# A change to a kernel

A Trainium2 kernel in Tile for eight cores. Each change is traced through the code before it is run; then its result is given, and at the end why.

## The inputs

From the reference program:

~~~python
D_MODEL = 1024
BATCH = 1
SEQ = 512
DEPTH = 2
CHUNK = 64
MEM_LEN = 256
POOL_GROUPS = 4
POOL_WINDOWS = (2, 4, 8, 16)
POOL_WIDTH = D_MODEL // 2
POOL_GC = POOL_WIDTH // POOL_GROUPS
N_HEADS = 8
HEAD_DIM = 64
ATTN_WIDTH = N_HEADS * HEAD_DIM
IDX_HEADS = 8
IDX_DIM = 64
TOPK_MAX = 256
Q_BLOCK = 128
ATTN_SCALE = HEAD_DIM ** -0.5
IDX_W_SCALE = (IDX_DIM ** -0.5) * (IDX_HEADS ** -0.5)
MEM_HEADS = 4
MEM_HEAD_DIM = 128
MEM_WIDTH = MEM_HEADS * MEM_HEAD_DIM
MEM_SCALE = MEM_HEAD_DIM ** -0.5
N_BRANCH = 3
REL_BUCKETS = 32
REL_MAX_DIST = 1024
EPS = 1e-6
NEG = -1e30
IN_SPLITS = (POOL_WIDTH, POOL_WIDTH,
             ATTN_WIDTH, ATTN_WIDTH, ATTN_WIDTH, ATTN_WIDTH,
             IDX_HEADS * IDX_DIM, IDX_DIM, IDX_HEADS,
             MEM_WIDTH, MEM_WIDTH,
             N_BRANCH * D_MODEL)
IN_COLS = sum(IN_SPLITS)
kernel_name = "hybrid_pool_dsa_mem_gated_trunk"
_drawn_inputs = setup_float32
def setup_float32(seed: int = 0) -> dict:
    key = jax.random.key(0)
    ks = jax.random.split(key, 14)
    f32 = jnp.float32
    nrm = lambda k, shape, scale: jax.random.normal(k, shape, f32) * scale
    return {
        "x": nrm(ks[0], (BATCH, SEQ, D_MODEL), 1.0),
        "mem": nrm(ks[1], (BATCH, MEM_LEN, D_MODEL), 1.0),
        "norm_g": 1.0 + nrm(ks[2], (DEPTH, D_MODEL), 0.02),
        "w_in": nrm(ks[3], (DEPTH, D_MODEL, IN_COLS), D_MODEL ** -0.5),
        "pool_w": nrm(ks[4], (DEPTH, POOL_GROUPS, POOL_GC, POOL_GC), POOL_GC ** -0.5),
        "pool_scale": 1.0 + nrm(ks[5], (DEPTH, POOL_WIDTH), 0.02),
        "mem_norm_g": 1.0 + nrm(ks[6], (DEPTH, D_MODEL), 0.02),
        "w_mem_kv": nrm(ks[7], (DEPTH, D_MODEL, 2 * MEM_WIDTH), D_MODEL ** -0.5),
        "w_branch": nrm(ks[8], (DEPTH, N_BRANCH, POOL_WIDTH, D_MODEL), POOL_WIDTH ** -0.5),
        "w_out": nrm(ks[9], (DEPTH, D_MODEL, D_MODEL), D_MODEL ** -0.5),
        "rel_bias": nrm(ks[10], (REL_BUCKETS, N_HEADS), 0.5),
        "final_g": 1.0 + nrm(ks[11], (D_MODEL,), 0.02),
    }
def setup_float32(seed=0):
    import zlib
    import numpy as np
    out = dict(_drawn_inputs(seed))
    spreads = {}
    factors = {'norm_g': 3.569, 'pool_scale': 6.372, 'mem_norm_g': 8.0, 'final_g': 2.829}
    for name, (base, spread) in spreads.items():
        noise = np.random.default_rng([zlib.crc32(name.encode()), seed]).standard_normal(out[name].shape)
        drawn = base * np.exp(spread * noise) if base else spread * noise
        out[name] = __import__('jax').numpy.asarray(drawn.astype(out[name].dtype))
    for name, factor in factors.items():
        out[name] = (out[name] * factor).astype(out[name].dtype)
    return out
def setup_inputs():
    return {k: jnp.asarray(v).astype(jnp.bfloat16) for k, v in setup_float32(0).items()}
~~~

## The kernel

This version passes the check below.

~~~python
import math
from contextlib import ExitStack
import ml_dtypes
import numpy as np
import concourse.bass as bass
from concourse import mybir
AF = mybir.ActivationFunctionType
ALU = mybir.AluOpType
AX = mybir.AxisListType
BF = mybir.dt.bfloat16
FH = mybir.dt.float16
F32 = mybir.dt.float32
ALL = ("core_a", "core_b", "hbm")
WINDOWS = (2, 4, 8, 16)
EPS = 1e-6
NEG = -1e30
C_IQ, C_MQZ, C_G = 3072, 3656, 4680
F_PU, F_PZ, F_Q, F_K, F_V, F_Z = 0, 4, 8, 12, 16, 20
HALO = 16
WINDOW = 1200 * 1024
GROUPS = [list(range(8))]
def input_shard_spec():
    return {
        "x": (None, ALL, None),
    }
def _rel_bucket(rel):
    half, max_exact = 16, 8
    n = np.abs(rel)
    nf = np.maximum(n, 1).astype(np.float32)
    large = max_exact + (
        np.log(nf / np.float32(max_exact)) / np.float32(math.log(1024 / max_exact)) * np.float32(half - max_exact)
    ).astype(np.int32)
    large = np.minimum(large, half - 1)
    return np.where(rel > 0, half, 0) + np.where(n < max_exact, n, large)
def _constants():
    bf = ml_dtypes.bfloat16
    u = np.arange(576)
    onehot = np.zeros((8, 32, 576), np.float32)
    adm_idx = np.zeros((8, 2, 256), np.float32)
    bands = np.zeros((8, 64 + HALO, 4, 64), np.float32)
    for c in range(8):
        b = _rel_bucket(u - 63 - 64 * c)
        onehot[c, b, u] = 1.0
        key = np.arange(512)
        adm_idx[c] = np.where(key < 64 * (c + 1), -key * 1e-30, NEG).reshape(2, 256)
        src = np.arange(64 + HALO)[:, None] - HALO
        dst = np.arange(64)[None, :]
        for g, w in enumerate(WINDOWS):
            inside = (src <= dst) & (src > dst - w) & (src + 64 * c >= 0)
            bands[c, :, g] = inside / np.minimum(dst + 64 * c + 1, w) - (src == dst)
    i128 = np.eye(128, dtype=np.float32)
    i64 = np.eye(64, dtype=np.float32)
    rev = np.kron(np.eye(2), i64[::-1]).astype(np.float32)
    dup = np.zeros((128, 2, 128), np.float32)
    dup[:64, 0, :64] = dup[:64, 0, 64:] = i64
    dup[64:, 1, :64] = dup[64:, 1, 64:] = i64
    i2 = np.concatenate([i64, i64], 0)
    cbf = np.concatenate([i128, rev, dup.reshape(128, 256)], 1).astype(bf)
    blk = np.kron(np.eye(2), np.ones((64, 64)))
    cfh = np.concatenate([i128, i2, i128 * 0.5, i2 * 0.5, blk], 1).astype(np.float16)
    return (
        onehot.astype(bf),
        adm_idx,
        bands.astype(np.float16),
        cbf,
        cfh,
        np.roll(i128, 64, 0),
    )
def kernel(tc, ins, outs):
    nc = tc.nc
    pe, dve, act, pool, sp = nc.tensor, nc.vector, nc.scalar, nc.gpsimd, nc.sync
    x, mem, w_in = ins["x"], ins["mem"], ins["w_in"]
    out = outs[0]
    onehot_c, admidx_c, bands_c, cbf_c, cfh_c, swap32_c = [nc.inline_tensor(a, n) for a, n in zip(
        _constants(), ["c_onehot", "c_admidx", "c_bands", "c_bf", "c_fh", "c_swap32"])]
    tscr = nc.dram_tensor("t_scratch", [8, 576], BF)
    sync = mybir.DependencyInfo(mybir.DependencyClass.Sync, mybir.DependencyReason.DATA)
    with ExitStack() as es:
        es.enter_context(tc.manual_schedule())
        cst = es.enter_context(tc.sbuf_pool(name="cst", bufs=1))
        wp = es.enter_context(tc.sbuf_pool(name="wp", bufs=3))
        w1 = es.enter_context(tc.sbuf_pool(name="w1", bufs=1))
        wk = es.enter_context(tc.sbuf_pool(name="wk", bufs=1))
        tm = es.enter_context(tc.sbuf_pool(name="tm", bufs=2))
        pl = es.enter_context(tc.psum_pool(name="pl", bufs=4))
        pm = es.enter_context(tc.psum_pool(name="pm", bufs=4))
        def mm_ps(shape, dt=F32):
            return pm.tile(shape, dt, name="mm", tag="mm")
        s8 = lambda ap: ap.rearrange("p (s f) -> p s f", s=8)
        L2 = range(2)
        loads = []
        def ld(dst, src, eng=sp, after=None):
            i = eng.dma_start(out=dst, in_=src)
            size = mybir.dt.size(dst.dtype) * math.prod(dst.shape)
            out_bytes = size
            for earlier, earlier_size in reversed(loads):
                out_bytes += earlier_size
                if out_bytes > WINDOW:
                    tc.add_manual_dep(i.ins, earlier.ins.name, sync, reason="bounded queue of loads")
                    break
            if after is not None:
                tc.add_manual_dep(i.ins, after.ins.name, sync, reason="load gives way")
            loads.append((i, size))
        x_sb = wk.tile([64, 1024], BF, name="x_sb", tag="acc")
        sp.dma_start(out=x_sb[:], in_=x[0, :, :])
        cbf = cst.tile([128, 512], BF, name="cbf")
        act.preload_act_table(AF.Exp)
        sp.dma_start(out=cbf[:, 0:128], in_=cbf_c[:, 0:128])
        ident, rev, dupm = cbf[:, 0:128], cbf[:, 128:256], cbf[:, 256:512]
        grow = cst.tile([8, 128], BF, name="grow")
        sp.dma_start(out=grow[:], in_=ins["norm_g"][0, :].rearrange("(k p) -> k p", p=128))
        grow2 = cst.tile([40, 128], BF, name="grow2")
        act.dma_start(out=grow2[0:8, :], in_=ins["norm_g"][1, :].rearrange("(k p) -> k p", p=128))
        act.dma_start(out=grow2[8:16, :], in_=ins["final_g"][:].rearrange("(k p) -> k p", p=128))
        act.dma_start(out=grow2[16:32, :], in_=ins["mem_norm_g"][:, :].rearrange("l (k p) -> (l k) p", p=128))
        act.dma_start(out=grow2[32:40, :], in_=ins["pool_scale"][:, :].rearrange("l (g p) -> (l g) p", p=128))
        ones = cst.tile([128, 128], F32, name="ones")
        dve.memset(ones[:], 1.0)
        onec = cst.tile([128, 1], BF, name="onec")
        dve.memset(onec[:], 1.0)
        mhalf = cst.tile([128, 2], F32, name="mhalf")
        dve.memset(mhalf[:], -0.5)
        ik_all = [cst.tile([128, 8, 64], FH, name=f"ik_all{l}") for l in L2]
        h_all = [cst.tile([128, 8, 8, 64], FH, name=f"h_all{l}") for l in L2]
        lin = [cst.tile([128, 24, 80], FH, name=f"lin{l}") for l in L2]
        mqz = [cst.tile([128, 8, 64], FH, name=f"mqz{l}") for l in L2]
        mkv = [cst.tile([128, 8, 256], FH, name=f"mkv{l}") for l in L2]
        k_all = [cst.tile([128, 8, 4, 64], FH, name=f"k_all{l}") for l in L2]
        v_all = [cst.tile([128, 8, 512], FH, name=f"v_all{l}") for l in L2]
        g_all = [cst.tile([128, 8, 3, 64], FH, name=f"g_all{l}") for l in L2]
        o_all = cst.tile([128, 8, 512], BF, name="o_all")
        shared = [t[:] for l in L2 for t in (ik_all[l], h_all[l], lin[l], mqz[l], mkv[l], k_all[l], g_all[l])]
        shared += [v_all[l][0:64] for l in L2] + [o_all[:]]
        cc = es.enter_context(tc.collective(replica_groups=GROUPS, shared_outs=shared, sems=17))
        sems = list(cc.sems)
        def send(dst, src, a2a=False, pat=None):
            s = sems.pop(0)
            kw = dict(rearrange=pat) if a2a else dict(repeat=pat)
            n = cc.remote_dma_broadcast_einops(dst, src, remote_sem=s, **kw)
            cc.wait_inc(s, n, acquire=[dst])
        W = [dict() for _ in L2]
        def load_w(l, name, cols, c0, src=w_in, after=None):
            t = w1.tile([128, 8, cols], BF, name=f"w_{name}", tag=f"w_{name}")
            src = src[l, :, bass.ds(c0, cols)].rearrange("(k p) c -> p k c", p=128)
            n = 2 if cols == 128 else 4
            for i in range(n):
                r = slice(8 // n * i, 8 // n * (i + 1))
                ld(t[:, r], src[:, r], after=after if i == 0 else None)
            W[l][name] = t
        def load_lin(l):
            load_w(l, "lin", 384, pid * 384)
        def load_mqz(l, after=None):
            load_w(l, "mqz", 128, pid * 128 + C_MQZ, after=after)
        def load_g(l):
            load_w(l, "g", 384, pid * 384 + C_G)
        def load_mkv(l):
            load_w(l, "mkv", 128, pid * 128, ins["w_mem_kv"])
        def load_idx(l):
            t = w1.tile([128, 8, 584], BF, name="w_idx", tag="w_idx")
            src = w_in[l, :, C_IQ:C_IQ + 584].rearrange("(k p) c -> p k c", p=128)
            ld(t[:, :, 512:584], src[:, :, 512:584])
            for i in range(4):
                ld(t[:, 2 * i:2 * i + 2, 0:512], src[:, 2 * i:2 * i + 2, 0:512])
            W[l]["idx"] = t
        def load_br(l, bs):
            for b in bs:
                t = wp.tile([128, 4, 1024], BF, name=f"w_br{b}", tag="w_br")
                src = ins["w_branch"][l, b, :, :].rearrange("(k p) c -> p k c", p=128)
                for i in range(4):
                    ld(t[:, i], src[:, i])
                W[l][f"br{b}"] = t
        def load_out(l):
            t = w1.tile([128, 8, 1024], BF, name="w_out", tag="w_out")
            src = ins["w_out"][l, :, :].rearrange("(k p) c -> p k c", p=128)
            for i in range(8):
                ld(t[:, i], src[:, i])
            W[l]["out"] = t
        load_idx(0)
        pid = sp.partition_id()
        cfh = cst.tile([128, 512], FH, name="cfh")
        ident_h, i2, ident_half, i2_half, blk = cfh[:, 0:128], cfh[:, 128:192], cfh[:, 192:320], cfh[:, 320:384], cfh[:, 384:512]
        ld(cfh[:], cfh_c[:, :])
        am = cst.tile([128, 256], F32, name="am")
        for hf in range(2):
            ld(am[64 * hf:64 * hf + 64, :], admidx_c[bass.ds(pid, 1), hf, :].broadcast_to([64, 256]))
        load_lin(0)
        mem_sb = wk.tile([128, 2, 1024], BF, name="mem_sb", tag="gt")
        for b in range(2):
            ld(mem_sb[:, b], mem[0, 128 * b:128 * b + 128, :])
        relb = cst.tile([32, 8], BF, name="relb")
        ld(relb[:], ins["rel_bias"][:, :])
        oh = cst.tile([32, 576], BF, name="oh")
        ld(oh[:], onehot_c[bass.ds(pid, 1), :, :].rearrange("a p c -> (a p) c"))
        load_mqz(0)
        load_mkv(0)
        load_g(0)
        band = cst.tile([64 + HALO, 4, 64], FH, name="band")
        ld(band[:], bands_c[bass.ds(pid, 1), :, :, :].rearrange("a p b c -> (a p) b c"))
        pw = cst.tile([128, 8, 128], BF, name="pw")
        ld(pw[:], ins["pool_w"][:, :, :, :].rearrange("l g p c -> p (l g) c"))
        ld(cbf[:, 128:512], cbf_c[:, 128:512])
        swap32 = cst.tile([128, 128], F32, name="swap32")
        ld(swap32[:], swap32_c[:, :])
        tsb = cst.tile([8, 576], BF, name="tsb")
        bias = cst.tile([128, 4, 512], BF, name="bias")
        def load_bias():
            ld(tscr[:, :], tsb[:])
            load_br(0, (0,))
            for t in range(4):
                for h2 in range(2):
                    src = bass.AP(tscr, (2 * t + h2) * 576, [[1, 64], [1, 512]])
                    ld(bias[64 * h2:64 * h2 + 64, t, :], src)
        xT = cst.tile([128, 8, 64], F32, name="xT")
        xg = wk.tile([128, 8, 64], F32, name="xg")
        sq = wk.tile([128, 8, 64], BF, name="sq")
        ssq = cst.tile([64, 2], F32, name="ssq")
        g32 = cst.tile([128, 6, 8], F32, name="g32")
        ident32 = cst.tile([128, 128], F32, name="ident32")
        i64f = ident32[0:64, 0:64]
        iqbd = cst.tile([128, 4, 128], FH, name="iqbd")
        qbd = cst.tile([128, 4, 128], FH, name="qbd")
        lin_st = cst.tile([128, 8, 3, 80], FH, name="lin_st")
        pool.tensor_copy(ident32[:], ident)
        pool.memset(iqbd[:], 0.0)
        xps = pm.tile([128, 8, 64], BF, name="xps", tag="mm")
        for k in range(8):
            pe.transpose(xps[:, k, :], x_sb[:, 128 * k:128 * k + 128], ident[0:64, 0:64])
        gps = pm.tile([128, 48], BF, name="gps", tag="mm")
        pe.transpose(gps[:, 0:8], grow[:], ident[0:8, 0:8])
        j0 = wk.tile([64, 512], BF, name="j0", tag="cur0")
        j1 = wk.tile([64, 512], BF, name="j1", tag="cur1")
        act.activation(j0[:], x_sb[:, 0:512], AF.Square, accum_out=ssq[:, 0:1])
        dve.tensor_tensor_reduce(j1[:], x_sb[:, 512:1024], x_sb[:, 512:1024], 1.0, 0.0, ALU.mult, ALU.add, ssq[:, 1:2])
        act.copy(g32[:, 0], gps[:, 0:8])
        zb = cst.tile([128, 512], BF, name="zb")
        pool.memset(zb[:], 0.0)
        def warm(n):
            ps = mm_ps([128, 512])
            for _ in range(n):
                pe.matmul(ps[:], zb[:, 0:128], zb[:], start=True, stop=True)
        def rsq(ms):
            rs = tm.tile(list(ms.shape), F32, name="rs")
            pool.tensor_tensor(rs[:], ms[:], mhalf[0:ms.shape[0], 0:1], op=ALU.pow)
            return rs
        def spread(rs):
            dgr = tm.tile([64, 64], F32, name="dgr")
            dve.tensor_scalar(dgr[:], i64f, rs[:], None, ALU.mult)
            bc = mm_ps([128, 64])
            pe.matmul(bc[:], ones[0:64, :], dgr[:], start=True, stop=True)
            return bc
        def gain(gi, j):
            r = slice(4 * j, 4 * j + 4)
            pool.tensor_tensor(xg[:, r], xT[:, r], g32[:, gi, r].unsqueeze(2).broadcast_to([128, 4, 64]), op=ALU.mult)
        def scaled(bc):
            h = wk.tile([128, 8, 64], FH, name="h_own")
            for j in range(2):
                r = slice(4 * j, 4 * j + 4)
                dve.tensor_tensor(h[:, r], xg[:, r], bc[:].unsqueeze(1).broadcast_to([128, 4, 64]), op=ALU.mult)
            return h
        def memg(l, k):
            return o_all[:, 4 * l + k // 2, 256 * (k % 2):256 * (k % 2) + 256].bitcast(FH)
        mrs = cst.tile([128, 2], F32, name="mrs")
        mdg = cst.tile([128, 2, 128], FH, name="mdg")
        def mem_stats():
            for b in range(2):
                junk = wk.tile([128, 1024], BF, name="junk", tag="tmp")
                act.activation(junk[:], mem_sb[:, b, :], AF.Square, accum_out=mrs[:, b:b + 1])
            pool.tensor_scalar(mrs[:], mrs[:], 1.0 / 1024, EPS, ALU.mult, ALU.add)
            pool.tensor_tensor(mrs[:], mrs[:], mhalf[:], op=ALU.pow)
        def mem_diag():
            for b in range(2):
                dve.tensor_scalar(mdg[:, b, :], ident_h, mrs[:, b:b + 1], None, ALU.mult)
        def mem_turn(k2):
            ps = mm_ps([128, 2, 256])
            for i in range(2):
                for b in range(2):
                    k = 2 * k2 + i
                    pe.matmul(ps[:, i, 128 * b:128 * b + 128], mem_sb[:, b, 128 * k:128 * k + 128], mdg[:, b, :], start=True, stop=True)
            return ps
        def mem_gain(k2, ps):
            for l in L2:
                for i in range(2):
                    k = 2 * k2 + i
                    if k2 % 2 == 0:
                        act.mul(memg(l, k), ps[:, i, :], g32[:, 3 + l, k:k + 1])
                    else:
                        dve.tensor_scalar(memg(l, k), ps[:, i, :], g32[:, 3 + l, k:k + 1], None, ALU.mult)
        def mem_kv(l):
            ps = mm_ps([128, 256])
            for k in range(8):
                pe.matmul(ps[:], W[l]["mkv"][:, k, :], memg(l, k), start=k == 0, stop=k == 7)
            own = wk.tile([128, 256], FH, name="mkv_own")
            act.copy(own[:], ps[:])
            return own
        mvT = wk.tile([128, 4, 2, 128], FH, name="mvT")
        def mem_v(l):
            ps = pm.tile([128, 4, 2, 128], FH, name="mvp", tag="mm")
            for h in range(4):
                for mb in range(2):
                    pe.transpose(ps[:, h, mb, :], mkv[l][:, 4 + h, 128 * mb:128 * mb + 128], ident_h)
            act.copy(mvT[:, 0:2], ps[:, 0:2])
            act.copy(mvT[:, 2:4], ps[:, 2:4])
        def setup_bias():
            tps = mm_ps([8, 512])
            tps2 = mm_ps([8, 64])
            pe.matmul(tps[:], relb[:], oh[:, 0:512], start=True, stop=True)
            pe.matmul(tps2[:], relb[:], oh[:, 512:576], start=True, stop=True)
            act.copy(tsb[:, 0:512], tps[:])
            act.copy(tsb[:, 512:576], tps2[:])
        ms = tm.tile([64, 1], F32, name="ms")
        dve.tensor_tensor(ms[:], ssq[:, 0:1], ssq[:, 1:2], op=ALU.add)
        dve.tensor_scalar(ms[:], ms[:], 1.0 / 1024, EPS, ALU.mult, ALU.add)
        rs = rsq(ms)
        for k in range(8):
            if k % 2:
                act.mul(xg[:, k], xps[:, k], g32[:, 0, k:k + 1])
            else:
                dve.tensor_scalar(xg[:, k], xps[:, k], g32[:, 0, k:k + 1], None, ALU.mult)
        warm(5)
        bc = spread(rs)
        warm(1)
        h = scaled(bc)
        for l in L2:
            w = W[l]
            wi = w["idx"]
            ikp = mm_ps([128, 64])
            for hf in range(2):
                for k in range(8):
                    pe.matmul(ikp[64 * hf:64 * hf + 64, :], wi[:, k, 512:576], h[:, k, :], start=k == 0, stop=k == 7, tile_position=(0, 64 * hf))
            ik_own = wk.tile([128, 64], FH, name="ik_own")
            ik_done = act.copy(ik_own[:], ikp[:])
            send(ik_all[l][:], ik_own[:], pat="R p f -> S p R f")
            send(h_all[l][:], h[:], pat="R p k f -> S p R k f")
            if l == 1:
                send(mkv[1][:], own[:], pat="R p f -> S p R f")
                load_mqz(1, ik_done)
                load_g(1)
                load_br(1, (0, 2, 1))
            if l == 0:
                act.copy(xT[:], xps[:])
                pe.transpose(gps[:, 8:48], grow2[:], ident[0:40, 0:40])
                act.copy(g32[:, 1:6], gps[:, 8:48].rearrange("p (a k) -> p a k", a=5))
                pool.memset(qbd[:], 0.0)
                pool.memset(lin_st[:, 0, :, 0:HALO], 0.0)
            for j in range(2):
                iqp = mm_ps([128, 2, 64])
                for t in range(2):
                    for k in range(8):
                        pe.matmul(iqp[:, t, :], wi[:, k, 256 * j + 128 * t:256 * j + 128 * t + 128], h[:, k, :], start=k == 0, stop=k == 7)
                for hf in range(2):
                    q = slice(64 * hf, 64 * hf + 64)
                    dst = iqbd[q, 2 * j:2 * j + 2, q]
                    if j == 0:
                        act.mul(dst, iqp[q], 0.125)
                    else:
                        dve.tensor_scalar(dst, iqp[q], 0.125, None, ALU.mult)
            iwp = mm_ps([128, 8])
            for hf in range(2):
                for k in range(8):
                    pe.matmul(iwp[64 * hf:64 * hf + 64, :], h[:, k, :], wi[:, k, 576:584], start=k == 0, stop=k == 7, tile_position=(0, 64 * hf))
            iws = tm.tile([128, 4], F32, name="iws")
            for hf in range(2):
                dve.tensor_copy(iws[64 * hf:64 * hf + 64, :], iwp[64 * hf:64 * hf + 64, hf::2])
            D = wk.tile([128, 4, 64], FH, name="D")
            dve.tensor_tensor(D[:], i2.unsqueeze(1).broadcast_to([128, 4, 64]), iws[:].unsqueeze(2).broadcast_to([128, 4, 64]), op=ALU.mult)
            warm(1)
            R = wk.tile([128, 4, 512], FH, name="R", tag="R")
            sps = mm_ps([128, 256])
            for t in range(4):
                sp_ = pl.tile([128, 512], F32, name="lg", tag="lg")
                pe.matmul(sp_[:], iqbd[:, t, :], ik_all[l][:], start=True, stop=True)
                if t % 2:
                    act.activation(R[:, t, :], sp_[:], AF.Relu)
                else:
                    dve.tensor_scalar(R[:, t, :], sp_[:], 0.0, None, ALU.max)
            if l == 0:
                mem_stats()
            for t in range(4):
                for hf in range(2):
                    pe.matmul(sps[64 * hf:64 * hf + 64, :], D[:, t, :], R[:, t, 256 * hf:256 * hf + 256], start=t == 0, stop=t == 3, tile_position=(0, 64 * hf))
            S = wk.tile([128, 256], F32, name="S")
            dve.tensor_tensor(S[:], sps[:], am[:], op=ALU.add)
            top = wk.tile([128, 128], F32, name="top")
            state = [S, 0]
            def tk(n):
                for _ in range(n):
                    cur, r = state
                    if r == 16:
                        return
                    dve.max(top[:, 8 * r:8 * r + 8], cur[:])
                    if r < 15:
                        nxt = wk.tile([128, 256], F32, name=f"cur{r % 2}")
                        dve.match_replace(nxt[:], top[:, 8 * r:8 * r + 8], cur[:], -3e38)
                        cur = nxt
                    state[:] = [cur, r + 1]
            for i in range(3):
                ps = mm_ps([128, 512])
                for k in range(8):
                    pe.matmul(ps[:], w["lin"][:, k, 128 * i:128 * i + 128], h_all[l][:, :, k, :], start=k == 0, stop=k == 7)
                act.copy(lin_st[:, :, i, HALO:], s8(ps[:]))
                act.copy(lin_st[:, 1:8, i, 0:HALO], s8(ps[:])[:, 0:7, 64 - HALO:])
                if l == 0 and i == 1:
                    tk(2)
                    mem_diag()
                    mem_gain(0, mem_turn(0))
            send(lin[l][:].rearrange("p (r i) f -> p r i f", i=3), lin_st[:], a2a=True, pat="R p S i f -> S p R i f")
            if l == 0:
                setup_bias()
                load_bias()
                load_br(0, (2, 1))
                tk(1)
                mem_gain(1, mem_turn(1))
                tk(1)
                mem_gain(2, mem_turn(2))
                tk(1)
            ps = mm_ps([128, 512])
            for k in range(8):
                pe.matmul(ps[:], w["mqz"][:, k, :], h_all[l][:, :, k, :], start=k == 0, stop=k == 7)
            mqz_st = wk.tile([128, 512], FH, name="mqz_st")
            act.copy(mqz_st[:], ps[:])
            send(mqz[l][:], s8(mqz_st[:]), a2a=True, pat="R p S f -> S p R f")
            if l == 0:
                mem_gain(3, mem_turn(3))
                tk(1)
                own = mem_kv(0)
                send(mkv[0][:], own[:], pat="R p f -> S p R f")
            gt = wk.tile([128, 8, 3, 64], FH, name="gt", tag="gt")
            def gates(i):
                ps = mm_ps([128, 512])
                for k in range(8):
                    pe.matmul(ps[:], w["g"][:, k, 128 * i:128 * i + 128], h_all[l][:, :, k, :], start=k == 0, stop=k == 7)
                act.activation(gt[:, :, i, :], s8(ps[:]), AF.Tanh, scale=0.5)
            def own_tile(f):
                return lin[l][:, f:f + 4, HALO:]
            gates(0)
            send(k_all[l][:], own_tile(F_K), pat="R p t f -> S p R t f")
            vps = pm.tile([64, 4, 128], FH, name="vps", tag="mm")
            for t in range(4):
                pe.transpose(vps[:, t, :], lin[l][:, F_V + t, HALO:], ident_h)
            v_own = wk.tile([64, 512], FH, name="v_own")
            act.copy(v_own[:], vps[:].rearrange("p t f -> p (t f)"))
            send(v_all[l][0:64], v_own[:], pat="R p f -> S p R f")
            vmove = lambda: sp.dma_start(out=v_all[l][64:128, 0::2, :], in_=v_all[l][0:64, 1::2, :])
            utp = pm.tile([64 + HALO, 4, 128], FH, name="utp", tag="mm")
            for g in range(4):
                pe.transpose(utp[:, g, :], lin[l][:, F_PU + g, :], ident_h)
            u = wk.tile([64 + HALO, 4, 128], FH, name="u")
            act.copy(u[:], utp[:])
            for hf in range(2):
                q = slice(64 * hf, 64 * hf + 64)
                pool.tensor_scalar(qbd[q, :, 64 * hf:64 * hf + 64], lin[l][q, F_Q:F_Q + 4, HALO:], 0.125, None, ALU.mult)
            def tanh(src):
                th = tm.tile([128, 4, 64], F32, name="th")
                act.activation(th[:], src, AF.Tanh, scale=0.5)
                return th
            def silu2(th, src, nm):
                o = wk.tile([128, 4, 64], F32, name=nm)
                dve.scalar_tensor_tensor(o[:], th[:], 1.0, src, ALU.add, ALU.mult)
                return o
            gates(1)
            th_pz = tanh(own_tile(F_PZ))
            pps = mm_ps([128, 4, 64])
            for g in range(4):
                pe.matmul(pps[:, g, :], u[:, g, :], band[:, g, :], start=True, stop=True)
            pld = wk.tile([128, 4, 64], FH, name="pld")
            act.copy(pld[:], pps[:])
            mem_v(l)
            mlg = mm_ps([128, 2, 256])
            for t in range(2):
                for hf in range(2):
                    pe.matmul(mlg[64 * hf:64 * hf + 64, t, :], mqz[l][:, 2 * t + hf, :], mkv[l][:, 2 * t + hf, :], start=True, stop=True, tile_position=(0, 64 * hf))
            tk(14 - state[1])
            pzs = silu2(th_pz, own_tile(F_PZ), "pzs")
            pool.tensor_tensor(pzs[:], pzs[:], g32[:, 5, 4 * l:4 * l + 4].unsqueeze(2).broadcast_to([128, 4, 64]), op=ALU.mult)
            nmx = tm.tile([128, 2], F32, name="nmx")
            dve.tensor_reduce(nmx[:], mlg[:], axis=AX.X, op=ALU.max, negate=True)
            nms = tm.tile([128, 2], F32, name="nms")
            dve.tensor_scalar(nms[:], nmx[:], 128 ** -0.5, None, ALU.mult)
            mP = wk.tile([128, 2, 256], FH, name="mP")
            msum = tm.tile([128, 2], F32, name="msum")
            for t in range(2):
                act.activation(mP[:, t, :], mlg[:, t, :], AF.Exp, bias=nms[:, t:t + 1], scale=128 ** -0.5, accum_out=msum[:, t:t + 1])
            th_mz = tanh(mqz[l][:, 4:8, :])
            gates(2)
            tk(1)
            mri = tm.tile([128, 2], F32, name="mri")
            dve.reciprocal(mri[:], msum[:])
            mdiag = wk.tile([128, 2, 128], FH, name="mdiag")
            for t in range(2):
                dve.tensor_scalar(mdiag[:, t, :], ident_half, mri[:, t:t + 1], None, ALU.mult)
            send(g_all[l][:], gt[:], a2a=True, pat="R p S a f -> S p R a f")
            gall = g_all[l][:].rearrange("p r i f -> p (r i) f")
            tk(16)
            vmove()
            if l == 0:
                load_mkv(1)
                load_out(0)
                load_idx(1)
                load_lin(1)
            else:
                load_out(1)
            lgs = []
            for t in range(4):
                lg = pl.tile([128, 512], F32, name="lg", tag="lg")
                pe.matmul(lg[:], qbd[:, t, :], k_all[l][:, :, t, :], start=True, stop=False)
                lgs.append(lg)
            th_z = tanh(own_tile(F_Z))
            mzs = silu2(th_mz, mqz[l][:, 4:8, :], "mzs")
            mpt = mm_ps([128, 2, 2, 128])
            for t in range(2):
                for mb in range(2):
                    pe.matmul(mpt[:, t, mb, :], mP[:, t, 128 * mb:128 * mb + 128], mdiag[:, t, :], start=True, stop=True)
            mPT = wk.tile([128, 2, 2, 128], FH, name="mPT")
            act.copy(mPT[:], mpt[:])
            mxp = mm_ps([128, 4, 64])
            for g in range(4):
                pe.matmul(mxp[:, g, :], pw[:, 4 * l + g, :], pld[:, g, :], start=True, stop=True)
            tps = mm_ps([128, 128])
            pe.matmul(tps[:], swap32[:], top[:, ::-1], start=True, stop=True)
            for t in range(4):
                pe.matmul(lgs[t][:], rev, bias[:, t, :], start=False, stop=False)
            zs = silu2(th_z, own_tile(F_Z), "zs")
            tb = tm.tile([128, 128], F32, name="tb")
            thr = tm.tile([128, 1], F32, name="thr")
            dve.scalar_tensor_tensor(tb[:], top[:], 0.5 * NEG, tps[:], ALU.max, ALU.max)
            dve.tensor_reduce(thr[:], tb[:], axis=AX.X, op=ALU.min)
            M = wk.tile([128, 256], BF, name="M")
            dve.tensor_scalar(M[:], S[:], thr[:], NEG, ALU.is_lt, ALU.mult)
            yp = wk.tile([128, 4, 64], FH, name="yp")
            dve.scalar_tensor_tensor(yp[:], mxp[:], 0.5, pzs[:], ALU.mult, ALU.mult)
            for t in range(4):
                for hf in range(2):
                    pe.matmul(lgs[t][:, 256 * hf:256 * hf + 256], dupm[:, 128 * hf:128 * hf + 128], M[:], start=False, stop=hf == 1)
            myp = mm_ps([128, 4, 64])
            for hd in range(4):
                for mb in range(2):
                    pe.matmul(myp[:, hd, :], mvT[:, hd, mb, :], mPT[:, hd // 2, mb, 64 * (hd % 2):64 * (hd % 2) + 64], start=mb == 0, stop=mb == 1)
            ym = wk.tile([128, 4, 64], FH, name="ym")
            acc = wk.tile([128, 8, 64], F32, name="acc", tag="acc")
            def branch(b, y):
                ps = mm_ps([128, 8, 64])
                for oc in range(8):
                    for k in range(4):
                        pe.matmul(ps[:, oc, :], w[f"br{b}"][:, k, 128 * oc:128 * oc + 128], y[:, k, :], start=k == 0, stop=k == 3)
                return ps
            yT = wk.tile([128, 4, 64], FH, name="yT")
            zr = wk.tile([128, 4, 64], F32, name="zr")
            sm = tm.tile([128, 4], F32, name="sm")
            PTs, Ps = [None] * 4, [None] * 4
            tmp = wk.tile([128, 8, 64], F32, name="tmp", tag="tmp")
            def soft(t):
                ng = tm.tile([128, 1], F32, name="ng")
                dve.tensor_reduce(ng[:], lgs[t][:], axis=AX.X, op=ALU.max, negate=True)
                Ps[t] = tm.tile([128, 512], FH, name="P")
                act.activation(Ps[t][:], lgs[t][:], AF.Exp, bias=ng[:], accum_out=sm[:, t:t + 1])
            def turn(t, how):
                ptp = pm.tile([128, 4, 128], FH, name="ptp", tag="mm")
                for i in range(4):
                    pe.transpose(ptp[:, i, :], Ps[t][:, 128 * i:128 * i + 128], ident_h)
                PT = tm.tile([128, 4, 128], FH, name="PT")
                n = dict(act=4, dve=0, both=2)[how]
                if n:
                    act.copy(PT[:, 0:n], ptp[:, 0:n])
                if n < 4:
                    dve.tensor_copy(PT[:, n:4], ptp[:, n:4])
                PTs[t] = PT
            def sums(j):
                ri = tm.tile([128, 2], F32, name="ri")
                dve.reciprocal(ri[:], sm[:, 2 * j:2 * j + 2])
                ir = tm.tile([128, 2, 64], FH, name="ir")
                dve.tensor_tensor(ir[:], i2_half.unsqueeze(1).broadcast_to([128, 2, 64]), ri[:].unsqueeze(2).broadcast_to([128, 2, 64]), op=ALU.mult)
                return mm_ps([128, 2, 64]), ir
            def zscale(j, bcz):
                r = slice(2 * j, 2 * j + 2)
                dve.tensor_tensor(zr[:, r], zs[:, r], bcz[:], op=ALU.mult)
            def values(t):
                yps = mm_ps([128, 64])
                for hf in range(2):
                    for e in range(4):
                        pe.matmul(yps[64 * hf:64 * hf + 64, :], v_all[l][:, 2 * e, 128 * t + 64 * hf:128 * t + 64 * hf + 64], PTs[t][:, e, 64 * hf:64 * hf + 64], start=e == 0, stop=e == 3, tile_position=(0, 64 * hf))
                return yps
            def gated(t, yps):
                dve.tensor_tensor(yT[:, t, :], yps[:], zr[:, t, :], op=ALU.mult)
            ps0 = branch(0, yp)
            soft(0)
            soft(1)
            soft(2)
            dve.tensor_tensor(ym[:], myp[:], mzs[:], op=ALU.mult)
            soft(3)
            bz = sums(0)
            turn(0, "dve")
            turn(1, "act")
            pe.matmul(bz[0][:], blk, bz[1][:], start=True, stop=True)
            zscale(0, bz[0])
            ps2 = branch(2, ym)
            dve.scalar_tensor_tensor(acc[:], gall[:, 0:8, :], 1.0, ps0[:], ALU.add, ALU.mult)
            y0 = values(0)
            turn(2, "act")
            gated(0, y0)
            y1 = values(1)
            dve.scalar_tensor_tensor(tmp[:], gall[:, 16:24, :], 1.0, ps2[:], ALU.add, ALU.mult)
            pool.tensor_tensor(acc[:], acc[:], tmp[:], op=ALU.add)
            turn(3, "act")
            bz = sums(1)
            pe.matmul(bz[0][:], blk, bz[1][:], start=True, stop=True)
            gated(1, y1)
            y2 = values(2)
            zscale(1, bz[0])
            gated(2, y2)
            y3 = values(3)
            gated(3, y3)
            ps = mm_ps([128, 8, 64])
            for k in range(4):
                for oc in range(8):
                    pe.matmul(ps[:, oc, :], w["br1"][:, k, 128 * oc:128 * oc + 128], yT[:, k, :], start=k + oc == 0, stop=k + oc == 10)
            mg = wk.tile([128, 8, 64], FH, name="mg")
            for j in range(4):
                r = slice(2 * j, 2 * j + 2)
                t1 = tm.tile([128, 2, 64], F32, name="mgt")
                dve.scalar_tensor_tensor(t1[:], gall[:, 8 + 2 * j:10 + 2 * j, :], 1.0, ps[:, r, :], ALU.add, ALU.mult)
                dve.tensor_tensor(mg[:, r, :], t1[:], acc[:, r, :], op=ALU.add)
            ops = [mm_ps([128, 4, 64]) for _ in range(2)]
            for kh in range(2):
                for j in range(2):
                    for oc in range(4):
                        for k in range(4 * kh, 4 * kh + 4):
                            c = 128 * (4 * j + oc)
                            pe.matmul(ops[j][:, oc, :], w["out"][:, k, c:c + 128], mg[:, k, :], start=k + oc == 0, stop=k + oc == 10)
            for j in range(2):
                r = slice(4 * j, 4 * j + 4)
                dve.scalar_tensor_tensor(xT[:, r], ops[j][:], 0.5, xT[:, r], ALU.mult, ALU.add)
                act.activation(sq[:, r], xT[:, r], AF.Square)
                gain(1 if l == 0 else 2, j)
            nh = 1 if l == 0 else 2
            ss = mm_ps([64 * nh, 1])
            for hf in range(nh):
                for k in range(8):
                    pe.matmul(ss[64 * hf:64 * hf + 64, :], sq[:, k, :], onec[:], start=k == 0, stop=k == 7, tile_position=(0, 64 * hf))
            ms = tm.tile([64 * nh, 1], F32, name="ms")
            dve.tensor_scalar(ms[:], ss[:], 1.0 / 1024, EPS, ALU.mult, ALU.add)
            if l == 0:
                own = mem_kv(1)
                bc = spread(rsq(ms))
                warm(1)
                h = scaled(bc)
        rs = rsq(ms)
        orow = wk.tile([128, 512], BF, name="orow", tag="mqz_st")
        for i in range(2):
            ps = mm_ps([128, 2, 128])
            for k in range(2):
                for j in range(2):
                    pe.transpose(ps[64 * j:64 * j + 64, k, :], xg[:, 4 * j + 2 * i + k, :], ident32[:], tile_position=(0, 64 * j))
            if i == 0:
                act.mul(orow[:, 0:256], ps[:].rearrange("p k f -> p (k f)"), rs[:])
            else:
                dve.tensor_scalar(orow[:, 256:512], ps[:].rearrange("p k f -> p (k f)"), rs[:], None, ALU.mult)
        send(o_all[:], orow[:], pat="R p f -> S p R f")
        ov = out[0, :, :].rearrange("(r q) c -> q r c", r=8)
        for j in range(2):
            for i in range(2):
                (sp if j else act).dma_start(out=ov[:, 4 * i:4 * i + 4, 512 * j:512 * j + 512], in_=o_all[64 * j:64 * j + 64, 4 * i:4 * i + 4, :])
~~~

## The check

Each version is built for the chip and then run in the instruction-level simulator with its race detector on. The run must end, and the outputs must be finite and agree with the reference within bounds. A version can fail by a data race, a semaphore race, a deadlock, NaN or inf, wrong values, a read of memory that it has not written, or a refusal by the build. The simulator fills memory that was never written with NaN and refuses most reads of bytes that still belong to an earlier tile. Tile gives a tile its slot at its first write; tiles of one tag take their slots in the order in which the code first writes them, while other ready work may be reordered; a deadlock over slots is found when the kernel is built.

## Change 1, to the kernel above

~~~diff
--- before.py
+++ after.py
@@ -110,10 +110,8 @@
         grow = cst.tile([8, 128], BF, name="grow")
         sp.dma_start(out=grow[:], in_=ins["norm_g"][0, :].rearrange("(k p) -> k p", p=128))
         grow2 = cst.tile([40, 128], BF, name="grow2")
-        act.dma_start(out=grow2[0:8, :], in_=ins["norm_g"][1, :].rearrange("(k p) -> k p", p=128))
-        act.dma_start(out=grow2[8:16, :], in_=ins["final_g"][:].rearrange("(k p) -> k p", p=128))
-        act.dma_start(out=grow2[16:32, :], in_=ins["mem_norm_g"][:, :].rearrange("l (k p) -> (l k) p", p=128))
-        act.dma_start(out=grow2[32:40, :], in_=ins["pool_scale"][:, :].rearrange("l (g p) -> (l g) p", p=128))
+        zb = cst.tile([128, 512], BF, name="zb")
+        dve.memset(zb[:], 0.0)
         ones = cst.tile([128, 128], F32, name="ones")
         dve.memset(ones[:], 1.0)
         onec = cst.tile([128, 1], BF, name="onec")
@@ -160,7 +158,7 @@
             src = w_in[l, :, C_IQ:C_IQ + 584].rearrange("(k p) c -> p k c", p=128)
             ld(t[:, :, 512:584], src[:, :, 512:584])
             for i in range(4):
-                ld(t[:, 2 * i:2 * i + 2, 0:512], src[:, 2 * i:2 * i + 2, 0:512])
+                ld(t[:, 2 * i:2 * i + 2, 0:512], src[:, 2 * i:2 * i + 2, 0:512], eng=act if l == 0 and i == 0 else sp)
             W[l]["idx"] = t
         def load_br(l, bs):
             for b in bs:
@@ -176,6 +174,10 @@
                 ld(t[:, i], src[:, i])
             W[l]["out"] = t
         load_idx(0)
+        sp.dma_start(out=grow2[0:8, :], in_=ins["norm_g"][1, :].rearrange("(k p) -> k p", p=128))
+        sp.dma_start(out=grow2[8:16, :], in_=ins["final_g"][:].rearrange("(k p) -> k p", p=128))
+        sp.dma_start(out=grow2[16:32, :], in_=ins["mem_norm_g"][:, :].rearrange("l (k p) -> (l k) p", p=128))
+        sp.dma_start(out=grow2[32:40, :], in_=ins["pool_scale"][:, :].rearrange("l (g p) -> (l g) p", p=128))
         pid = sp.partition_id()
         cfh = cst.tile([128, 512], FH, name="cfh")
         ident_h, i2, ident_half, i2_half, blk = cfh[:, 0:128], cfh[:, 128:192], cfh[:, 192:320], cfh[:, 320:384], cfh[:, 384:512]
@@ -222,9 +224,9 @@
         lin_st = cst.tile([128, 8, 3, 80], FH, name="lin_st")
         pool.tensor_copy(ident32[:], ident)
         pool.memset(iqbd[:], 0.0)
-        xps = pm.tile([128, 8, 64], BF, name="xps", tag="mm")
+        xps = [pm.tile([128, 4, 64], BF, name=f"xps{j}", tag="mm") for j in range(2)]
         for k in range(8):
-            pe.transpose(xps[:, k, :], x_sb[:, 128 * k:128 * k + 128], ident[0:64, 0:64])
+            pe.transpose(xps[k // 4][:, k % 4, :], x_sb[:, 128 * k:128 * k + 128], ident[0:64, 0:64])
         gps = pm.tile([128, 48], BF, name="gps", tag="mm")
         pe.transpose(gps[:, 0:8], grow[:], ident[0:8, 0:8])
         j0 = wk.tile([64, 512], BF, name="j0", tag="cur0")
@@ -232,8 +234,6 @@
         act.activation(j0[:], x_sb[:, 0:512], AF.Square, accum_out=ssq[:, 0:1])
         dve.tensor_tensor_reduce(j1[:], x_sb[:, 512:1024], x_sb[:, 512:1024], 1.0, 0.0, ALU.mult, ALU.add, ssq[:, 1:2])
         act.copy(g32[:, 0], gps[:, 0:8])
-        zb = cst.tile([128, 512], BF, name="zb")
-        pool.memset(zb[:], 0.0)
         def warm(n):
             ps = mm_ps([128, 512])
             for _ in range(n):
@@ -263,8 +263,11 @@
         mdg = cst.tile([128, 2, 128], FH, name="mdg")
         def mem_stats():
             for b in range(2):
-                junk = wk.tile([128, 1024], BF, name="junk", tag="tmp")
-                act.activation(junk[:], mem_sb[:, b, :], AF.Square, accum_out=mrs[:, b:b + 1])
+                junk = wk.tile([128, 1024], BF, name="junk", tag="tmp" if b else "acc")
+                if b:
+                    act.activation(junk[:], mem_sb[:, b, :], AF.Square, accum_out=mrs[:, b:b + 1])
+                else:
+                    dve.tensor_tensor_reduce(junk[:], mem_sb[:, b, :], mem_sb[:, b, :], 1.0, 0.0, ALU.mult, ALU.add, mrs[:, b:b + 1])
             pool.tensor_scalar(mrs[:], mrs[:], 1.0 / 1024, EPS, ALU.mult, ALU.add)
             pool.tensor_tensor(mrs[:], mrs[:], mhalf[:], op=ALU.pow)
         def mem_diag():
@@ -311,11 +314,9 @@
         dve.tensor_tensor(ms[:], ssq[:, 0:1], ssq[:, 1:2], op=ALU.add)
         dve.tensor_scalar(ms[:], ms[:], 1.0 / 1024, EPS, ALU.mult, ALU.add)
         rs = rsq(ms)
-        for k in range(8):
-            if k % 2:
-                act.mul(xg[:, k], xps[:, k], g32[:, 0, k:k + 1])
-            else:
-                dve.tensor_scalar(xg[:, k], xps[:, k], g32[:, 0, k:k + 1], None, ALU.mult)
+        for k in range(4):
+            dve.tensor_scalar(xg[:, k], xps[0][:, k], g32[:, 0, k:k + 1], None, ALU.mult)
+            act.mul(xg[:, 4 + k], xps[1][:, k], g32[:, 0, 4 + k:5 + k])
         warm(5)
         bc = spread(rs)
         warm(1)
@@ -337,7 +338,8 @@
                 load_g(1)
                 load_br(1, (0, 2, 1))
             if l == 0:
-                act.copy(xT[:], xps[:])
+                for j in range(2):
+                    act.copy(xT[:, 4 * j:4 * j + 4], xps[j][:])
                 pe.transpose(gps[:, 8:48], grow2[:], ident[0:40, 0:40])
                 act.copy(g32[:, 1:6], gps[:, 8:48].rearrange("p (a k) -> p a k", a=5))
                 pool.memset(qbd[:], 0.0)
@@ -373,8 +375,6 @@
                     act.activation(R[:, t, :], sp_[:], AF.Relu)
                 else:
                     dve.tensor_scalar(R[:, t, :], sp_[:], 0.0, None, ALU.max)
-            if l == 0:
-                mem_stats()
             for t in range(4):
                 for hf in range(2):
                     pe.matmul(sps[64 * hf:64 * hf + 64, :], D[:, t, :], R[:, t, 256 * hf:256 * hf + 256], start=t == 0, stop=t == 3, tile_position=(0, 64 * hf))
@@ -399,19 +399,21 @@
                     pe.matmul(ps[:], w["lin"][:, k, 128 * i:128 * i + 128], h_all[l][:, :, k, :], start=k == 0, stop=k == 7)
                 act.copy(lin_st[:, :, i, HALO:], s8(ps[:]))
                 act.copy(lin_st[:, 1:8, i, 0:HALO], s8(ps[:])[:, 0:7, 64 - HALO:])
-                if l == 0 and i == 1:
+                if l == 0 and i == 0:
+                    tk(1)
+                    mem_stats()
                     tk(2)
                     mem_diag()
-                    mem_gain(0, mem_turn(0))
             send(lin[l][:].rearrange("p (r i) f -> p r i f", i=3), lin_st[:], a2a=True, pat="R p S i f -> S p R i f")
             if l == 0:
                 setup_bias()
                 load_bias()
                 load_br(0, (2, 1))
                 tk(1)
-                mem_gain(1, mem_turn(1))
+                mts = [mem_turn(0), mem_turn(1)]
+                mem_gain(0, mts[0])
                 tk(1)
-                mem_gain(2, mem_turn(2))
+                mem_gain(1, mts[1])
                 tk(1)
             ps = mm_ps([128, 512])
             for k in range(8):
@@ -420,10 +422,10 @@
             act.copy(mqz_st[:], ps[:])
             send(mqz[l][:], s8(mqz_st[:]), a2a=True, pat="R p S f -> S p R f")
             if l == 0:
-                mem_gain(3, mem_turn(3))
+                mts = [mem_turn(2), mem_turn(3)]
+                mem_gain(2, mts[0])
+                mem_gain(3, mts[1])
                 tk(1)
-                own = mem_kv(0)
-                send(mkv[0][:], own[:], pat="R p f -> S p R f")
             gt = wk.tile([128, 8, 3, 64], FH, name="gt", tag="gt")
             def gates(i):
                 ps = mm_ps([128, 512])
@@ -433,6 +435,9 @@
             def own_tile(f):
                 return lin[l][:, f:f + 4, HALO:]
             gates(0)
+            if l == 0:
+                own = mem_kv(0)
+                send(mkv[0][:], own[:], pat="R p f -> S p R f")
             send(k_all[l][:], own_tile(F_K), pat="R p t f -> S p R t f")
             vps = pm.tile([64, 4, 128], FH, name="vps", tag="mm")
             for t in range(4):
@@ -520,14 +525,14 @@
             for t in range(4):
                 pe.matmul(lgs[t][:], rev, bias[:, t, :], start=False, stop=False)
             zs = silu2(th_z, own_tile(F_Z), "zs")
+            yp = wk.tile([128, 4, 64], FH, name="yp")
+            dve.scalar_tensor_tensor(yp[:], mxp[:], 0.5, pzs[:], ALU.mult, ALU.mult)
             tb = tm.tile([128, 128], F32, name="tb")
             thr = tm.tile([128, 1], F32, name="thr")
             dve.scalar_tensor_tensor(tb[:], top[:], 0.5 * NEG, tps[:], ALU.max, ALU.max)
             dve.tensor_reduce(thr[:], tb[:], axis=AX.X, op=ALU.min)
             M = wk.tile([128, 256], BF, name="M")
             dve.tensor_scalar(M[:], S[:], thr[:], NEG, ALU.is_lt, ALU.mult)
-            yp = wk.tile([128, 4, 64], FH, name="yp")
-            dve.scalar_tensor_tensor(yp[:], mxp[:], 0.5, pzs[:], ALU.mult, ALU.mult)
             for t in range(4):
                 for hf in range(2):
                     pe.matmul(lgs[t][:, 256 * hf:256 * hf + 256], dupm[:, 128 * hf:128 * hf + 128], M[:], start=False, stop=hf == 1)
@@ -536,9 +541,9 @@
                 for mb in range(2):
                     pe.matmul(myp[:, hd, :], mvT[:, hd, mb, :], mPT[:, hd // 2, mb, 64 * (hd % 2):64 * (hd % 2) + 64], start=mb == 0, stop=mb == 1)
             ym = wk.tile([128, 4, 64], FH, name="ym")
-            acc = wk.tile([128, 8, 64], F32, name="acc", tag="acc")
+            acc = wk.tile([128, 8, 64], FH, name="acc", tag="acc")
             def branch(b, y):
-                ps = mm_ps([128, 8, 64])
+                ps = pl.tile([128, 8, 64], F32, name="br", tag="lg") if b else mm_ps([128, 8, 64])
                 for oc in range(8):
                     for k in range(4):
                         pe.matmul(ps[:, oc, :], w[f"br{b}"][:, k, 128 * oc:128 * oc + 128], y[:, k, :], start=k == 0, stop=k == 3)
@@ -546,24 +551,22 @@
             yT = wk.tile([128, 4, 64], FH, name="yT")
             zr = wk.tile([128, 4, 64], F32, name="zr")
             sm = tm.tile([128, 4], F32, name="sm")
-            PTs, Ps = [None] * 4, [None] * 4
-            tmp = wk.tile([128, 8, 64], F32, name="tmp", tag="tmp")
+            Pall = wk.tile([128, 4, 512], FH, name="Pall", tag="R")
+            PTs, ptps, Ps = [None] * 4, [None] * 4, [None] * 4
+            tmp = wk.tile([128, 8, 64], FH, name="tmp", tag="tmp")
             def soft(t):
                 ng = tm.tile([128, 1], F32, name="ng")
                 dve.tensor_reduce(ng[:], lgs[t][:], axis=AX.X, op=ALU.max, negate=True)
-                Ps[t] = tm.tile([128, 512], FH, name="P")
-                act.activation(Ps[t][:], lgs[t][:], AF.Exp, bias=ng[:], accum_out=sm[:, t:t + 1])
+                Ps[t] = Pall[:, t]
+                act.activation(Ps[t], lgs[t][:], AF.Exp, bias=ng[:], accum_out=sm[:, t:t + 1])
             def turn(t, how):
                 ptp = pm.tile([128, 4, 128], FH, name="ptp", tag="mm")
                 for i in range(4):
                     pe.transpose(ptp[:, i, :], Ps[t][:, 128 * i:128 * i + 128], ident_h)
-                PT = tm.tile([128, 4, 128], FH, name="PT")
-                n = dict(act=4, dve=0, both=2)[how]
-                if n:
-                    act.copy(PT[:, 0:n], ptp[:, 0:n])
-                if n < 4:
-                    dve.tensor_copy(PT[:, n:4], ptp[:, n:4])
-                PTs[t] = PT
+                PT = wk.tile([128, 4, 128], FH, name=f"PT{t}")
+                if how == "act":
+                    act.copy(PT[:], ptp[:])
+                PTs[t], ptps[t] = PT, ptp
             def sums(j):
                 ri = tm.tile([128, 2], F32, name="ri")
                 dve.reciprocal(ri[:], sm[:, 2 * j:2 * j + 2])
@@ -584,42 +587,43 @@
             ps0 = branch(0, yp)
             soft(0)
             soft(1)
+            dve.tensor_tensor(ym[:], myp[:], mzs[:], op=ALU.mult)
             soft(2)
-            dve.tensor_tensor(ym[:], myp[:], mzs[:], op=ALU.mult)
             soft(3)
-            bz = sums(0)
-            turn(0, "dve")
+            ps2 = branch(2, ym)
+            turn(0, "dve0")
+            bz0 = sums(0)
             turn(1, "act")
-            pe.matmul(bz[0][:], blk, bz[1][:], start=True, stop=True)
-            zscale(0, bz[0])
-            ps2 = branch(2, ym)
+            pe.matmul(bz0[0][:], blk, bz0[1][:], start=True, stop=True)
+            turn(2, "act")
+            dve.tensor_copy(PTs[0][:], ptps[0][:])
+            zscale(0, bz0[0])
+            y0 = values(0)
+            turn(3, "act")
             dve.scalar_tensor_tensor(acc[:], gall[:, 0:8, :], 1.0, ps0[:], ALU.add, ALU.mult)
-            y0 = values(0)
-            turn(2, "act")
+            bz1 = sums(1)
             gated(0, y0)
             y1 = values(1)
+            pe.matmul(bz1[0][:], blk, bz1[1][:], start=True, stop=True)
+            gated(1, y1)
             dve.scalar_tensor_tensor(tmp[:], gall[:, 16:24, :], 1.0, ps2[:], ALU.add, ALU.mult)
-            pool.tensor_tensor(acc[:], acc[:], tmp[:], op=ALU.add)
-            turn(3, "act")
-            bz = sums(1)
-            pe.matmul(bz[0][:], blk, bz[1][:], start=True, stop=True)
-            gated(1, y1)
+            zscale(1, bz1[0])
             y2 = values(2)
-            zscale(1, bz[0])
             gated(2, y2)
             y3 = values(3)
             gated(3, y3)
-            ps = mm_ps([128, 8, 64])
+            dve.tensor_tensor(acc[:], acc[:], tmp[:], op=ALU.add)
+            ps = pl.tile([128, 8, 64], F32, name="br", tag="lg")
             for k in range(4):
                 for oc in range(8):
                     pe.matmul(ps[:, oc, :], w["br1"][:, k, 128 * oc:128 * oc + 128], yT[:, k, :], start=k + oc == 0, stop=k + oc == 10)
             mg = wk.tile([128, 8, 64], FH, name="mg")
             for j in range(4):
                 r = slice(2 * j, 2 * j + 2)
-                t1 = tm.tile([128, 2, 64], F32, name="mgt")
+                t1 = tm.tile([128, 2, 64], FH, name="mgt")
                 dve.scalar_tensor_tensor(t1[:], gall[:, 8 + 2 * j:10 + 2 * j, :], 1.0, ps[:, r, :], ALU.add, ALU.mult)
                 dve.tensor_tensor(mg[:, r, :], t1[:], acc[:, r, :], op=ALU.add)
-            ops = [mm_ps([128, 4, 64]) for _ in range(2)]
+            ops = [pl.tile([128, 4, 64], F32, name="op", tag="lg") for _ in range(2)]
             for kh in range(2):
                 for j in range(2):
                     for oc in range(4):
~~~

### Trace

Step 1. The hunks, in order.
- The grow2 loads leave the ACT queue. zb becomes an early DVE memset.
- load_idx issues one piece from ACT. The grow2 loads reappear on SP after `load_idx(0)`.
- xps becomes two [128,4,64] tiles of PSUM tag "mm" (4 slots). The Pool memset of zb goes.
- mem_stats: block 0 moves to DVE with junk in tag "acc"; block 1 stays on ACT with tag "tmp".
- The xg scaling and the xT copies follow the split xps.
- mem_stats, mem_diag, mem_turn, mem_gain, mem_kv(0) and the mkv[0] send move later.
- yp moves above tb. acc, tmp and mgt become fp16.
- Branches 2 and 1 and ops move to pool pl, tag "lg" (4 slots). Pall takes tag "R". PT0..PT3 are single tiles.
- The tail of soft, turn, sums and values is reordered, and the acc add moves from Pool to DVE.

Step 2. Early loads. grow2 is read first by `pe.transpose(gps[:, 8:48], grow2[:], ...)`, after its four SP DMAs, which cover rows 0:8, 8:16, 16:32 and 32:40, all 40. zb is written by DVE before `warm` reads it. Byte window: 128·8·72·2 = 147456 plus 4·262144 gives 1196032, below 1228800, so the fifth piece gets no dependency, as before. The ACT-issued piece writes `t[:, 0:2, 0:512]`, disjoint from the others. The Trainium skill's DMA page says transfers are not ordered by their queue and that completion is what counts; the matmul's dependency is on each piece's write, so a change of queue removes nothing.

Step 3. xps indices. k=0 writes xps[0][:,0], k=3 xps[0][:,3], k=4 xps[1][:,0], k=7 xps[1][:,3]. Each run is 64 bf16, even and 4-byte aligned, so the transpose lands as addressed. The scaling loop reads xps[0][:,k] with g32 column k and xps[1][:,k] with column 4+k, k=0..3: all eight are covered. The xT copies write 0:4 and 4:8. These agree.

Step 4. Do the mm slots suffice at the head? First writes: xps0 (A), xps1 (B), gps (C), warm(5) (D), then bc, warm(1), ikp. xps0 and xps1 live until `act.copy(xT...)` and gps until `act.copy(g32[:, 1:6]...)`, all after ikp. So bc must take D once warm(5) ends, and warm(1) must then wait for bc.

bc's readers are the two multiplications in `scaled(bc)`, which stand after `warm(1)` in the code. They are on DVE and need xg and bc, neither of which comes from warm(1). xg needs only xps, g32[:,0] and gps[:,0:8]. So the PE waits for DVE, and DVE waits for nothing behind that PE wait. Then ikp takes D after warm(1), and `act.copy(ik_own...)` and the xT copies free D, A and B. The chain is acyclic, provided ready DVE work may pass a blocked PE write, which the stated order rule allows. A builder that walked strictly in code order would stop here. This is the tightest place so far.

Step 5. mem_stats. Tag "acc" holds x_sb (1024·2 = 2048 bytes), junk (2048) and acc (now 1024). x_sb's readers, the eight transposes and the two squares, precede junk. `dve.tensor_tensor_reduce` has the form already used for j1: two SBUF inputs from partition 0, fp32 accumulator. mrs columns 0 and 1 are both written before the Pool operations, and mem_diag follows. mem_sb was loaded under tag "gt"; gt is first written by gates(0), after mem_turn(2) and mem_turn(3). No stale bytes arise.

Step 6. tk counts at l=0: 1, 3, 4, 5, 6, 7, then `tk(14 - state[1])` gives 7 more, then 1, then tk(16) to 16. At l=1 the middle call runs 14. top is filled in all 16 groups.

Step 7. Sends. `sems=17`; l=0 uses ik, h, lin, mqz, mkv, k, v, g = 8; l=1 also 8; o_all 1. The total is 17. mkv[0] now comes after mqz and before k_all, identically on all cores. mem_kv(0) runs after all four mem_gain calls, so memg(0, 0..7) is written. mkv[0] is first read in mem_v and mlg, both later than the send. Its weights are replaced only by load_mkv(1), later.

Step 8. mm during the memory work: tps, tps2, mt0, mt1 are four tiles. The ACT copies free the first two, mem_gain the others. No PE write among them feeds on its own release.

Step 9. Does moving ps2 into "lg" lock against lgs? lgs[0..3] hold all four slots until soft(t). ps2's first matmul follows soft(0..3) in the code and ym comes from myp and mzs, so exp(0) frees a slot without ps2. Branch 1 and the two ops tiles use further freed slots. In layer 1 the four sp_ tiles wait for DVE reads of ps2, ps and ops, all already placed ahead. No cycle there.

Step 10. mm in the tail. First writes: ps0, ptp0, ptp1, bz0, ptp2, y0, ptp3, y1, bz1, y2, y3. bz0 is first written after turn(1). ptp1 is freed by the ACT copy, so at ptp2 the live ones are ps0, ptp0, bz0 and ptp2: four. y0 reads PTs[0], and the DVE copy that writes it also frees ptp0. DVE then runs zscale(0), acc (frees ps0), sums(1), gated(0), gated(1), tmp, zscale(1), gated(2), gated(3). gated(0) and gated(1) need zr[:,0:2] from zscale(0); gated(2) needs zscale(1), which needs bz1, issued before y2. All waits point backwards.

Step 11. SBUF names and lifetimes. `Pall[:, t]` is [128,512]; R is 4·512·2 = 4096 bytes, as is Pall. R's readers (sps matmuls) precede soft(0); layer 1's R follows all turns. PT0..PT3 take 4·1024 bytes, where P and PT formerly took 2·1024 each. No growth. PTs[0] is written by `dve.tensor_copy(PTs[0][:], ptps[0][:])` before values(0); PT1..3 by ACT before values(1..3).

Step 12. fp16 for acc, tmp, mgt. mg was already fp16. With gains of 3.569 and 6.372 branch values stay in the tens to hundreds, far below 65504; rounding near 5e-4 relative matches mg's. The acc add is complete before the mg loop reads it. The scalar_tensor_tensor operations have a single PSUM input each.

Step 13. Weighing. No wrong index, unwritten read or lost wait was found. The riskiest new access is warm(1)'s write into the only remaining mm slot; it is closed by the two `dve.tensor_tensor(h[:, r], xg[:, r], bc[:]...)` reads, which depend on nothing behind that write. A slot deadlock at the build is the chief residual risk. The forecast is a pass.

Verdict before the run: it passes the check (chance of passing: 77 in 100).

### Result

The version passed the check.

## Why change 1 passed

A near version deadlocked:

~~~text
concourse.bass_interp.DeadlockException: Deadlock detected!
Tile PT_829 (needed by I-850, InstTensorCopy from kernel.py::598) is waiting for a slot of tag 'PT' (without tag= or offset=, a tile's tag is its name) of pool 'tm' (bufs=2); all of that tag's slots are held by PT_840, PT_848.
If the tiles on a line above must be live at the same time, raise bufs= for their tag or give some of them another tag.
Core 0, ins I-851, InstTensorTensor from kernel.py::577 deadlocked waiting for instruction I-850, InstTensorCopy from kernel.py::598 to start in instruction I-851
[cut]
~~~

From that version to this one:

~~~diff
--- before.py
+++ after.py
@@ -552,4 +552,5 @@
             zr = wk.tile([128, 4, 64], F32, name="zr")
             sm = tm.tile([128, 4], F32, name="sm")
+            Pall = wk.tile([128, 4, 512], FH, name="Pall", tag="R")
             PTs, ptps, Ps = [None] * 4, [None] * 4, [None] * 4
             tmp = wk.tile([128, 8, 64], FH, name="tmp", tag="tmp")
@@ -557,11 +558,11 @@
                 ng = tm.tile([128, 1], F32, name="ng")
                 dve.tensor_reduce(ng[:], lgs[t][:], axis=AX.X, op=ALU.max, negate=True)
-                Ps[t] = tm.tile([128, 512], FH, name="P")
-                act.activation(Ps[t][:], lgs[t][:], AF.Exp, bias=ng[:], accum_out=sm[:, t:t + 1])
+                Ps[t] = Pall[:, t]
+                act.activation(Ps[t], lgs[t][:], AF.Exp, bias=ng[:], accum_out=sm[:, t:t + 1])
             def turn(t, how):
                 ptp = pm.tile([128, 4, 128], FH, name="ptp", tag="mm")
                 for i in range(4):
                     pe.transpose(ptp[:, i, :], Ps[t][:, 128 * i:128 * i + 128], ident_h)
-                PT = tm.tile([128, 4, 128], FH, name="PT")
+                PT = wk.tile([128, 4, 128], FH, name=f"PT{t}")
                 if how == "act":
                     act.copy(PT[:], ptp[:])
~~~

The easiest place to break is the late write of PT0. `turn(0, "dve0")` makes the tile but copies nothing; its first write, `dve.tensor_copy(PTs[0][:], ptps[0][:])`, stands after the ACT copies of `turn(1, "act")` and `turn(2, "act")`. A tile takes its slot at its first write, and tiles of one tag take slots in the order of those writes; that rule is given with the check.

In the near version every PT shared tag 'PT' of pool 'tm' with bufs=2. The message says PT_829 waits for a slot, needed by the tensor copy I-850, while PT_840 and PT_848 hold both. Counted from the hunk headers, line 598 of that version is `dve.tensor_copy(PTs[0][:], ptps[0][:])`, so PT_829 is PT0; the holders, made after it but written before it, are PT1 and PT2. PT1 and PT2 are released by `values(1)` and `values(2)`, which follow `values(0)` on the PE, and `values(0)` reads PT0: a cycle. I-851, whose line 577 is the multiplication in `zscale`, is only the DVE instruction queued behind the copy.

Here `wk.tile([128, 4, 128], FH, name=f"PT{t}")` gives each its own tag and slot, so PT0 never competes with PT1 or PT2. The former 'P' tiles became slices of `Pall`, which reuses tag "R" after its readers. The part of the message shown names no P tile; that move alone was not run.

On a chip. No chip run of this version is shown, and a pass in the simulator leaves that open.

The trace in hindsight. Step 11 came nearest: it saw the separate names and the copy before `values(0)`, but closed on write-before-read and space (4·1024 bytes against 2·1024 + 2·1024), and did not say that a shared two-slot tag would deadlock. Step 13 ranked `warm(1)` riskiest; the near run shows the tighter line was the PT name. Step 1 is false in one detail: it lists `mem_diag` among the calls that move later, but `mem_diag()` goes from the `i == 1` pass of the lin loop to the `i == 0` pass, earlier in the code, though behind one more round of `tk`. Nothing in the verdict rests on it. The value range in step 12 ("tens to hundreds") was an estimate. The result settles, for this build, the doubt in step 4 about code order and the slot chains of steps 8 to 10; the fp16 `acc` and `tmp` stayed inside the check's bounds on these inputs.

To carry over. When a change delays a tile's first write past those of later tiles of its tag, count the slots in first-write order, and check that the holders can be released without the delayed tile.
